# A change to a kernel

A Trainium2 kernel in raw Bass. Each change is traced through the code before it is run; then its result is given, and at the end why.

## The inputs

From the reference program:

~~~python
D_MODEL = 1024
BATCH = 1
SEQ = 1024
DEPTH = 2
PE_DIM = 256
HEAD_DIM = 64
ROPE_THETA = 10000.0
ATT_WIDTH = 3 * D_MODEL // 8
ATT_HEADS = ATT_WIDTH // HEAD_DIM
Q_RANK = D_MODEL // 4
IDX_HEADS = 8
IDX_DIM = 64
TOPK_MAX = 256
Q_BLOCK = 128
RWKV_WIDTH = 3 * D_MODEL // 8
RWKV_HEADS = RWKV_WIDTH // HEAD_DIM
DECAY_RANK = 64
ICLR_RANK = 64
GATE_RANK = 128
GN_EPS = 64e-5
POOL_WINDOWS = (2, 4, 8, 16)
POOL_WIDTH = D_MODEL - ATT_WIDTH - RWKV_WIDTH
POOL_GROUP = POOL_WIDTH // len(POOL_WINDOWS)
A_SIZES = (Q_RANK, HEAD_DIM, HEAD_DIM, IDX_DIM, IDX_HEADS)
B_SIZES = (RWKV_WIDTH, RWKV_WIDTH, RWKV_WIDTH, DECAY_RANK, ICLR_RANK, GATE_RANK)
A_COLS = sum(A_SIZES)
B_COLS = sum(B_SIZES)
N_IN = A_COLS + B_COLS + POOL_WIDTH
MIX_WIDTH = ATT_WIDTH + RWKV_WIDTH + POOL_WIDTH
D_FF = 4 * D_MODEL
ALPHA = (2 * DEPTH) ** 0.25
BETA = (8 * DEPTH) ** -0.25
LN_EPS = 1e-5
RMS_EPS = 1e-6
kernel_name = 'hymba_dsa_rwkv7_pool_deepnorm'
~~~

The reference program's inputs, by name, type and shape:

~~~text
x: float32 [1, 1024, 1024]
p: float32 [2, 1, 1024, 256]
positions: int32 [1, 1024]
ln_emb_g: float32 [1024]
ln_emb_b: float32 [1024]
w_in: float32 [2, 1024, 2120]
w_uq: float32 [2, 256, 384]
w_uqi: float32 [2, 256, 512]
attn_norm_g: float32 [2, 384]
rwkv_mu: float32 [2, 1408]
rwkv_w0: float32 [2, 384]
rwkv_w2: float32 [2, 64, 384]
rwkv_a0: float32 [2, 384]
rwkv_a2: float32 [2, 64, 384]
rwkv_g2: float32 [2, 128, 384]
rwkv_k_k: float32 [2, 384]
rwkv_k_a: float32 [2, 384]
rwkv_r_k: float32 [2, 6, 64]
rwkv_lnx_g: float32 [2, 384]
rwkv_lnx_b: float32 [2, 384]
pool_w: float32 [2, 4, 64, 64]
pool_scale: float32 [2, 256]
w_out: float32 [2, 1024, 1024]
ln1_g: float32 [2, 1024]
ln1_b: float32 [2, 1024]
mlp_w1: float32 [2, 1024, 4096]
mlp_w2: float32 [2, 4096, 1024]
pe_proj: float32 [2, 256, 1024]
pe_gate: float32 [2, 1024, 1024]
pe_gate_b: float32 [2, 1024]
ln2_g: float32 [2, 1024]
ln2_b: float32 [2, 1024]
~~~

## The kernel

This version passes the check below. Parts that the changes do not touch are left out, as marked.

~~~python
from contextlib import ExitStack
import numpy as np
import concourse.bass as bass
from concourse import mybir
F32 = mybir.dt.float32
F32R = mybir.dt.float32r
I32 = mybir.dt.int32
ALU = mybir.AluOpType
ACT = mybir.ActivationFunctionType
ds = bass.ds
P = 128
DM = 1024
S = 1024
DEPTH = 2
KT = DM // P
HALF = 512
NB = S // P
HD = 64
NH = 6
NP = NH // 2
IH = 8
# ... lines 22 to 33 left out
DECAY = float(np.exp(-0.5))
# ... lines 35 to 41 left out
ZW = 18
CQ0, CQ1, KIK, KIKSW, VAIW, PZ0, PZ1, WA, GL = range(9)
R0, K0, V0 = 9, 12, 15
BR, BK, BV, BW, BG = 0, 3, 6, 9, 10
B_OF = {WA: BW, GL: BG, **{R0 + i: BR + i for i in range(3)}, **{K0 + i: BK + i for i in range(3)},
# ... lines 47 to 66 left out
W_LAYER = ZW + N_WOUT + N_GATE + N_MLP
MLP0 = ZW + N_WOUT + N_GATE
GAP_SLOTS = [(MLP0 - 1 - i) % RING for i in range(GAP)]
assert W_LAYER % RING == 0 and MLP0 % RING == 0 and N_F % RING == 0 and 2 * FT == KT
ATTENTION = [("s", 0), ("s", 1), ("lg", 2), ("lg", 3), ("pt", 0), ("pt", 1), ("pv", 0), ("s", 2), ("pv", 1), ("s", 3),
             ("lg", 4), ("lg", 5), ("pt", 2), ("pt", 3), ("pv", 2), ("s", 4), ("pv", 3), ("s", 5), ("lg", 6), ("lg", 7),
             ("pt", 4), ("pt", 5), ("pv", 4), ("pv", 5), ("fin", 0)]
ROUNDS = TOPK // 8
HEAD_START = 4
TOP_ORDER = [3, 4, 5, 6, 7, 2]
ATT_AT = {b: i for i, b in enumerate([0, 1] + TOP_ORDER)}
SLOT = {b: i % 2 for b, i in ATT_AT.items()}
Z_HALVES = {3: 4, 4: 4, 5: 5, 6: 5, 7: 6, 2: 2}
def attention_items(b, lg=None):
    items = [("lg", lg, 0), ("lg", lg, 1)] if lg else []
    return items + [(what, lg if what == "lg" else b, h) for what, h in ATTENTION if what != "lg" or lg]
def columns(item):
    kind, b, _ = item
    keys = (b + 1) * P
    return {"z": KT * HALF, "lg": keys, "s": keys, "pt": keys // 4, "pv": keys, "iq": 16 * P, "q": 12 * P}.get(kind, 0)
def spread_in(items, extra):
    out, k, done, whole = [], 0, 0, sum(columns(item) for item in items)
    for item in items:
        while k < len(extra) and (2 * k + 1) * whole <= 2 * done * len(extra):
            out.append(extra[k])
            k += 1
# ... lines 93 to 98 stand in the diff
    z = early + [item for item in z if item not in early]
    first, second, last = TOP_ORDER[0], TOP_ORDER[1], TOP_ORDER[-1]
    plan = z[:4] + [("iq", first, 0), z[4], ("q", 0, 0)] + z[5:7]
# ... lines 102 to 108 stand in the diff
    for b in TOP_ORDER:
        items = attention_items(before[b], after.get(b))
        n = Z_HALVES[b]
        items = [z[at]] + spread_in(items, z[at + 1:at + n - 1]) + [z[at + n - 1]]
        at += n
        if after.get(b) in after:
# ... lines 115 to 125 stand in the diff
        self.full, self.free = full, free
        self.n = len(uses)
        self.at = {u: i for i, u in enumerate(uses)}
        loud = [u for u in uses if u not in silent]
        self.n_full = len(loud)
        self.at_full = {u: i for i, u in enumerate(loud)}
        assert len(self.at) == self.n
    def before(self, turn, use):
        return turn * self.n + (self.at[use] + 1)
    def written(self, turn, use):
        return turn * self.n_full + (self.at_full[use] + 1)
    def read(self, turn, use):
        return turn * self.n + (self.at[use] + 2)
def trunk(nc, xT, pT, pos, w_in, w_uq, w_lr, w_pool, w_out, w_gate, w_pe, w_1, w_2, par, emb, con1, con2, out):
    cs_dram = nc.dram_tensor("cs_scratch", (2, P, S), F32, kind="Internal").ap()
    with ExitStack() as ctx:
        def sb(name, shape, scope=ctx, dt=F32):
            return scope.enter_context(nc.sbuf_tensor(name, shape, dt))
        def sem(name):
            return ctx.enter_context(nc.semaphore(name))
# ... lines 146 to 151 left out
        def par_col(name, i):
            return PAR[:, PCOL[name] + i:PCOL[name] + i + 1]
        ident, block_ones, mean_ones, causal = cc("ident"), cc("block"), cc("mean"), cc("causal")
# ... lines 155 to 167 left out
        BZ = sb("BZ", [P, 11, S])
# ... lines 169 to 173 left out
        VT = sb("VT", [P, NB, 72], m)
        IW = sb("IW", [P, NB, IH], m)
        UQ = sb("UQ", [P, 14, 2, P], m)
        SC = sb("SC", [P, 2, S], m)
        WK = sb("WK", [P, 2, S], m)
        R = sb("R", [P, 2, S], m)
# ... lines 180 to 187 left out
        SM = sb("SM", [P, NB, NH], m)
# ... lines 189 to 255 left out
        BK_ = [banks[0][:, :], banks[1][:, :], banks[2][:, :], banks[3][:, :], wide1[:, 0:HALF], wide1[:, HALF:],
               wide2[:, 0:HALF], wide2[:, HALF:]]
        WIDE = [wide1, wide2]
        NARROW = [BK_[2], BK_[3]]
        w_landed = [sem(f"w_landed{i}") for i in range(RING)]
        w_used = sem("w_used")
        tables_landed, uqi_landed, uq_landed = sem("tables_landed"), sem("uqi_landed"), sem("uq_landed")
        par_landed, dup_landed, rwkv_landed, pe_landed = (
            sem(n) for n in ("par_landed", "dup_landed", "rwkv_landed", "pe_landed"))
        x_landed = [sem(f"x_landed{i}") for i in range(2)]
        pos_landed, con_landed, cs_stored, out_stored = (
            sem(n) for n in ("pos_landed", "con_landed", "cs_stored", "out_stored"))
        met = sem("met")
        passed = sem("passed")
# ... lines 270 to 272 left out
        cos_ready, cs_ready = sem("cos_ready"), sem("cs_ready")
        ln_sq_later = sem("ln_sq_later")
        ln_mu, ln_xc, ln_sq, ln_sqf, ln_var, ln_std, ln_xn, ln_out = (
            sem(n) for n in ("ln_mu", "ln_xc", "ln_sq", "ln_sqf", "ln_var", "ln_std", "ln_xn", "ln_out"))
        plan = mix_plan()
        wide_uses, narrow_uses = ([], []), []
        for kind, b, h in plan:
            if kind in ("lg", "s", "pt"):
                wide_uses[h % 2].append((kind, b, h))
            elif kind == "rms":
                for c in range(3):
                    wide_uses[c % 2].append(("o", c))
            elif kind in ("vt", "iq", "q") or (kind == "pv" and h == 0):
                narrow_uses.append((kind, b))
# ... lines 287 to 296 stand in the diff
        prep_seq = [("n", 0), ("a", 0), ("e", 0), ("a", 1), ("e", 1), ("a", 2), ("e", 2)] + \
                   [("w", i) for i in range(3)] + [("p", i) for i in range(2)]
        for n, u in enumerate(prep_seq):
            for hf in range(2):
                prep_uses[2 * (n % 2) + hf].append(u)
        prep = [Bank(sem(f"prep_full{i}"), sem(f"prep_free{i}"), prep_uses[i]) for i in range(4)]
        prep_no = {u: n % 2 for n, u in enumerate(prep_seq)}
        tanh_done, key_sq, key_norm = (sem(n) for n in ("tanh_done", "key_sq", "key_norm"))
# ... lines 305 to 315 left out
        rb = [Bank(sem(f"rw_full{i}"), sem(f"rw_free{i}"), loop_uses[i]) for i in range(8)]
        px_ones, exps_ready, v_staged, r_copied, tilde_ready, masked, decay_used, seeds_ready = (
            sem(n) for n in ("px_ones", "exps_ready", "v_staged", "r_copied", "tilde_ready", "masked", "decay_used",
# ... lines 319 to 335 left out
        post_full, post_vector, post_scalar = (sem(n) for n in ("post_full", "post_vector", "post_scalar"))
        y_rstd = sem("y_rstd")
        y_sq, y_scaled, y_affine, bonus_in, bonus_half = (
            sem(n) for n in ("y_sq", "y_scaled", "y_affine", "bonus_in", "bonus_half"))
        def post_bank(use, hf):
            return BK_[2 * (post_seq.index(use) % 4) + hf]
        def post_written(e, L, use, hf):
            e.wait_ge(post_full, L * (2 * len(post_seq)) + (2 * post_seq.index(use) + hf + 1))
        def post_read(e, L, use, hf):
            order, count = (by_vector, post_vector) if use in by_vector else (by_scalar, post_scalar)
            e.wait_ge(count, L * (2 * len(order)) + (2 * order.index(use) + hf + 1))
        N_DENSE = FT + KT
        D_USES = (N_WOUT + KT + FB * N_DENSE) // 2
        d_full = [sem(f"d_full{i}") for i in range(4)]
        d_free = [sem(f"d_free{i}") for i in range(4)]
        pe_full = [sem(f"pe_full{i}") for i in range(4)]
        pe_free = [sem(f"pe_free{i}") for i in range(4)]
        gate_ready, relu_h, square_ready, high_ready, low_ready, w_high = (
            sem(n) for n in ("gate_ready", "relu_h", "square_ready", "high_ready", "low_ready", "w_high"))
        w_low, high_x, low_x = sem("w_low"), sem("high_x"), sem("low_x")
        m_high, m_low = sem("m_high"), sem("m_low")
# ... lines 357 to 372 left out
        def settle(e):
            e.sem_inc(passed, 1)
# ... lines 375 to 381 left out
        def _(e):
            e.dma_start(C1[:, :], con1).then_inc(con_landed, 16)
            e.dma_start(EMB[:, :], emb).then_inc(con_landed, 16)
            e.dma_start(BZ[:, 0, :].bitcast(I32), pos.broadcast_to([P, S])).then_inc(pos_landed, 16)
# ... lines 386 to 396 left out
            with e.Fori(0, DEPTH) as L:
# ... lines 398 to 406 left out
                for hf in range(2):
                    e.wait_ge(kik_done, L * 2 + (hf + 1))
# ... lines 409 to 425 left out
                for i in range(ZW + RING, MLP0 - GAP):
                    weight_block(L, i)
                    if i == ZW + N_WOUT + 1:
                        e.wait_ge(d_full[3], L * D_USES + N_WOUT // 2)
                        settle(e)
# ... lines 431 to 442 left out
        def _(e):
# ... lines 444 to 453 left out
                        e.matmul(BK_[6 + hf], mean_ones, SQ[:, 2 * hf + kt % 2, :], start=kt == 0, stop=kt == KT - 1)\
                         .then_inc(ln_sqf, 1)
            e.sem_inc(w_used, RING)
            for b in zbank + wide + [narrow] + prep + rb:
                e.sem_inc(b.free, 1)
            for s in d_free + pe_free:
                e.sem_inc(s, 1)
            e.sem_inc(relu_used, 2)
            e.wait_ge(con_landed, 32)
            layer_norm(0, x_landed)
            e.drain().then_inc(met, 1)
            def ring_wait(L, i):
                e.wait_ge(w_landed[i % RING], L * landed_per_layer(i % RING) + landed_before(i))
            def z_half(L, i, hf):
# ... lines 468 to 471 left out
                e.wait_ge(zbank[hf].free, zbank[hf].before(L, i))
# ... lines 473 to 476 left out
                mm.then_inc((zbank[0].full, w_used)[hf], 1)
# ... lines 478 to 486 left out
            def logits(L, b, h):
                n, w, lo = (b + 1) * P, h % 2, HD * (h % 2)
                if h == 0:
                    e.wait_ge(narrow.free, narrow.read(L, ("iq", b)))
                e.wait_ge(wide[w].free, wide[w].before(L, ("lg", b, h)))
                for c in range(0, n, HALF):
                    c1 = min(n, c + HALF)
                    mm = e.matmul(WIDE[w][:, c:c1], IQ[lo:lo + HD, h // 2, :], IK2[lo:lo + HD, c:c1],
                                  start=True, stop=True)
                mm.then_inc(wide[w].full, 1)
            def attention(L, what, b, h):
                n, w, lo = (b + 1) * P, h % 2, HD * (h % 2)
                if what == "s":
                    if h == 0:
                        e.wait_ge(narrow.free, narrow.read(L, ("q", b)))
                    e.wait_ge(wide[w].free, wide[w].before(L, (what, b, h)))
# ... lines 503 to 506 left out
                    mm.then_inc(wide[w].full, 1)
                elif what == "pt":
                    e.wait_ge(wide[w].free, wide[w].before(L, (what, b, h)))
                    e.wait_ge(probs_ready, L * (NB * NH) + (ATT_AT[b] * NH + h + 1))
                    for kt in range(b + 1):
                        mm = e.transpose(WIDE[w][:, kt * P:(kt + 1) * P], PB[:, w, kt * P:(kt + 1) * P], ident)
                    mm.then_inc(wide[w].full, 1)
                else:
                    if h == 0:
                        e.wait_ge(narrow.free, narrow.before(L, ("pv", b)))
                    e.wait_ge(wide[w].free, wide[w].read(L, ("pt", b, h)))
# ... lines 518 to 523 left out
            def was_read(T, bank, use):
                e.wait_ge(rb[bank].free, rb[bank].read(T, use))
# ... lines 526 to 712 left out
            with e.Fori(0, DEPTH) as L:
                for kind, b, h in plan:
                    if kind == "z":
                        z_half(L, b, h)
                    elif kind == "iq":
# ... lines 718 to 720 left out
                        if b in (TOP_ORDER[0], NB // 2):
                            hf = b // (NB // 2)
                            e.wait_ge(zbank[hf].free, zbank[hf].read(L, CQ1))
# ... lines 724 to 728 left out
                    elif kind == "vt":
                        e.wait_ge(zbank[b].free, zbank[b].read(L, VAIW))
# ... lines 731 to 739 left out
                    elif kind == "rms":
                        e.wait_ge(rms_done, L + 1)
                        for c in range(3):
                            w = c % 2
                            e.wait_ge(wide[w].free, wide[w].before(L, ("o", c)))
                            for t in range(NB):
                                mm = e.transpose(WIDE[w][:, t * P:(t + 1) * P], OT[:, t, 2 * c:2 * c + 2, :], ident)
                            mm.then_inc(wide[w].full, 1)
# ... lines 748 to 839 left out
        def _(e):
            def layer_norm(u, gain=None, offset=None, dst=None, high=None, between=None):
# ... lines 842 to 851 left out
                for n in range(2 * KT):
                    hf, kt = n // KT, n % KT
                    if high is not None:
                        e.wait_ge(ln_out, u * 16 + (n + 1))
                        e.activation(high[:, kt, hs(hf)], Y[:, kt, hs(hf)], ACT.Copy).then_inc(high_x, 1)
                    else:
                        e.wait_ge(ln_xn, u * 16 + (n + 1))
                        e.activation(dst[:, kt, hs(hf)], Y[:, kt, hs(hf)], ACT.Identity, bias=offset(kt),
                                     scale=gain(kt)).then_inc(ln_out, 1)
            def tables():
# ... lines 862 to 865 left out
                for j in range(2):
                    e.wait_ge(cos_ready, j + 1)
                    e.dma_start(cs_dram[j], BZ[:, 4 + j, :]).then_inc(cs_stored, 16)
# ... lines 869 to 871 left out
            def attention(L, what, b, h):
                n, w, seq = (b + 1) * P, h % 2, ATT_AT[b] * NH + h
                if what == "s":
                    e.wait_ge(max_ready, L * (NB * NH) + (seq + 1))
                    e.activation(PB[:, w, 0:n], PB[:, w, 0:n], ACT.Exp, bias=NM[:, b, h:h + 1],
                                 scale=HD ** -0.5, accum_out=SM[:, b, h:h + 1]).then_inc(probs_ready, 1)
                else:
                    e.wait_ge(wide[w].full, wide[w].written(L, (what, b, h)))
                    if seq >= 2:
                        e.wait_ge(pv_done, L * (NB * NH) + (seq - 1))
                    e.activation(PT[:, w, 0:b + 1, :], WIDE[w][:, 0:n].rearrange("p (k q) -> p k q", q=P),
                                 ACT.Copy).then_inc(wide[w].free, 1)
            def exps(t):
                sl = tile_columns(t)
                for p in range(NP):
                    e.activation(PX[:, p, :, 1:CH + 1], LP[:, p, sl].rearrange("p (c t) -> p c t", c=2), ACT.Exp,
                                 scale=-DECAY).then_inc(exps_ready, 1)
                e.activation(PI[:, :, :], LP[:, :, sl], ACT.Exp, scale=DECAY).then_inc(exps_ready, 1)
            def stage_v(t):
                e.activation(VS[:, :, :], BZ[:, BV:BV + 3, tile_columns(t)], ACT.Copy).then_inc(v_staged, 1)
            def rwkv_tile(T, t, more):
                def copy(bank, use, dst, src):
                    e.wait_ge(rb[bank].full, rb[bank].written(T, use))
                    e.activation(dst, src, ACT.Copy).then_inc(rb[bank].free, 1)
# ... lines 896 to 901 left out
                e.activation(GT[:, :, :], AR[:, :, 1, :], ACT.Copy).then_inc(r_copied, 1)
# ... lines 903 to 925 left out
                sl = tile_columns(t)
                for c in range(2):
                    e.wait_ge(rb[4 + c].full, rb[4 + c].written(T, f"Y{c}"))
                    e.activation(LP[:, :, sl][:, :, chunk(c)],
                                 BK_[4 + c][:, 3 * HD:6 * HD].rearrange("p (a t) -> p a t", a=3), ACT.Copy)\
                     .then_inc(rb[4 + c].free, 1)
            with e.Fori(0, DEPTH) as L:
                for kind, b, h in plan:
                    if kind == "z" and b not in (KIK, KIKSW):
                        if b in (CQ0, CQ1):
                            dst = A3[:, b - CQ0, :]
                        elif b == VAIW:
                            dst = PT[:, 0, :, :].rearrange("p k q -> p (k q)")
                        elif b in (PZ0, PZ1):
                            dst = PZ[:, b - PZ0, :]
                        else:
                            dst = BZ[:, B_OF[b], :]
                        if h == 0:
                            e.wait_ge(zbank[0].full, zbank[0].written(L, b))
                        else:
                            e.wait_ge(w_used, L * W_LAYER + (RING + b + 1))
                        e.activation(dst[:, hs(h)], BK_[h], ACT.Copy).then_inc(zbank[h].free, 1)
                    elif kind == "lg":
                        n, w = (b + 1) * P, h % 2
# ... lines 950 to 955 stand in the diff
                        e.wait_ge(par_landed, L * 16 + 16)
                        e.wait_ge(sumsq_ready, L + 1)
                        e.activation(SD[:, :], SS[:, :], ACT.Sqrt, bias=RMS_EPS, scale=1.0 / (NH * HD))\
                         .then_inc(rms_std, 1)
                        for c in range(3):
                            w = c % 2
                            e.wait_ge(wide[w].full, wide[w].written(L, ("o", c)))
                            e.activation(A3[:, c, :], WIDE[w][:, :], ACT.Copy, scale=par_col("ag", c))\
                             .then_inc(wide[w].free, 1)
                meet(e, L, 0)
                for i in range(NP):
                    for hf in range(2):
                        e.activation(T1[:, i, hs(hf)], BZ[:, BK + i, hs(hf)], ACT.Square, scale=par_col("kk", i))\
                         .then_inc(key_sq, 1)
                e.activation(BZ[0:HD, BW, :], BZ[0:HD, BW, :], ACT.Tanh).then_inc(tanh_done, 1)
                for what, i in prep_seq:
# ... lines 972 to 974 left out
                    for hf in range(2):
# ... lines 976 to 978 left out
                        if what == "w":
                            ins = e.activation(LP[:, i, hs(hf)], ps, ACT.Sigmoid, bias=par_col("w0", i))
                        elif what == "a":
                            ins = e.activation(KA[:, i, hs(hf)], ps, ACT.Sigmoid, bias=par_col("a0", i))
                        elif what == "n":
# ... lines 984 to 1006 left out
                for i in range(NP):
                    e.wait_ge(y_scaled, L * 3 + (i + 1))
                    e.activation(LP[:, i, :], LP[:, i, :], ACT.Identity, bias=par_col("lb", i),
                                 scale=par_col("lg", i)).then_inc(y_affine, 1)
                meet(e, L, 2)
                def split_high(L, i, f=0):
# ... lines 1013 to 1023 left out
                    e.activation(WH[:, split_seq(i) % 2, :, :], WR[:, i % RING, :, :], ACT.Copy).then_inc(w_high, 1)
                split_high(L, ZW)
                for kt in range(KT):
                    e.activation(MH[:, kt, :], mixed[kt], ACT.Copy).then_inc(m_high, 1)
# ... lines 1028 to 1032 left out
                for mt in range(KT):
                    if 0 < mt < KT - 1:
                        split_high(L, ZW + N_WOUT + mt + 1)
                    for hf in range(2):
                        b = 2 * (mt % 2) + hf
                        e.wait_ge(d_full[b], L * D_USES + ((N_WOUT + mt) // 2 + 1))
                        e.activation(RB[:, b, :], BK_[b], ACT.Sigmoid, bias=par_col("gb", mt)).then_inc(gate_ready, 1)
                with e.Fori(0, FB) as f:
                    split_high(L, MLP0, f)
                    for j in range(FT):
# ... lines 1043 to 1048 left out
                        for hf in range(2):
                            b = 2 * (n % 2) + hf
                            e.wait_ge(square_ready, L * (2 * FT * FB) + f * (2 * FT) + (2 * j + hf + 1))
                            e.activation(HH[:, j, hs(hf)], RB[:, b, :], ACT.Copy).then_inc(high_ready, 1)
                    for j in range(FT + 1, N_F):
                        split_high(L, MLP0 + j, f)
                layer_norm(L * 2 + 2, lambda kt: par_col("l2g", kt), lambda kt: par_col("l2b", kt), X)
                meet(e, L, 3)
        @block.gpsimd
        def _(e):
            def layer_norm(u):
                for kt in range(KT):
                    e.wait_ge(ln_xc, u * 16 + (KT + kt + 1))
                    if kt >= 2:
                        e.wait_ge(ln_sqf, u * 16 + (KT + kt - 1))
                    if not isinstance(u, int):
                        settle(e)
                    y = Y[:, kt, hs(1)]
# ... lines 1067 to 1090 stand in the diff
                    else:
                        e.memset(dst[:, 0:POOL_HALO], 0.0)
                        e.tensor_copy(dst[:, POOL_HALO:POOL_HALO + 1], z[:, 0:1])
                        e.tensor_tensor(dst[:, POOL_HALO + 1:n], z[:, 1:HALF], z[:, 0:HALF - 1], ALU.add)
                    e.drain()
                    valid = 1
                    for step in (2,) if j == 0 else (2, 4, 8):
                        src, dst, valid = dst, src, valid + step
                        e.tensor_tensor(dst[:, valid:n], src[:, valid:n], src[:, valid - step:n - step], ALU.add)
                        e.drain()
                    first = 0
                    for lo, win in ((0, src), (HD, dst)):
                        q = slice(lo, lo + HD)
                        if hf == 0:
                            first = 16
                            e.tensor_tensor(win[q, POOL_HALO:POOL_HALO + first], win[q, POOL_HALO:POOL_HALO + first],
                                            C1[q, CC["invc"] + 16 * j:CC["invc"] + 16 * (j + 1)], ALU.mult)
                        e.tensor_scalar(win[q, POOL_HALO + first:n], win[q, POOL_HALO + first:n],
                                        C1[q, CC["invw"] + j:CC["invw"] + j + 1], None, ALU.mult)
                        e.drain()
                        e.tensor_tensor(z[q, hs(hf)], win[q, POOL_HALO:n], z[q, hs(hf)], ALU.subtract)
                        e.drain()
            def tilde(T, t):
                sl = tile_columns(t)
# ... lines 1115 to 1117 left out
                for k, src, px in ((0, KK[:, :, sl], slice(0, CH)), (1, BZ[:, BR:BR + 3, sl], slice(1, CH + 1))):
# ... lines 1119 to 1121 left out
                e.tensor_tensor(BT[:, :, :], KA[:, :, sl], PI[:, :, :], ALU.mult).then_inc(tilde_ready, 1)
                e.tensor_tensor(KTL[:, :, :], BZ[:, BK:BK + 3, sl], PI[:, :, :], ALU.mult).then_inc(tilde_ready, 1)
# ... lines 1124 to 1129 left out
            def rwkv_tile(T, t, more):
                am = AM[:, :, 0, :]
                for lo, hi, banks in ((0, 4, ((0, "hE"), (1, "hO"))), (4, 6, ((2, "aE"), (3, "aO")))):
                    for bank, use in banks:
                        e.wait_ge(rb[bank].free, rb[bank].read(T, use))
                    settle(e)
# ... lines 1136 to 1140 left out
                    e.tensor_tensor(TT[:, hh, :], TT[:, hh, :], spread(i64, hi - lo), ALU.add)\
# ... lines 1142 to 1144 left out
                if more:
                    e.wait_ge(rb[5].full, rb[5].written(T, "tA"))
                    e.wait_ge(r_copied, T + 1)
                    settle(e)
                    tilde(T + 1, t + 1)
            with e.Fori(0, DEPTH) as L:
                e.wait_ge(par_landed, L * 16 + 16)
# ... lines 1152 to 1158 stand in the diff
                        e.tensor_tensor(WK[:, w, 0:n], WK[:, w, 0:n], SC[:, w, 0:n], ALU.subtract)
# ... lines 1160 to 1173 stand in the diff
                tilde(L * NB, 0)
                with e.Fori(0, NB - 1) as t:
                    rwkv_tile(L * NB + t, t, True)
                rwkv_tile(L * NB + (NB - 1), NB - 1, False)
                for i in range(NP):
                    e.wait_ge(bonus_half, L * 3 + (i + 1))
                    settle(e)
                    e.tensor_tensor(G3[:, i, :], G3[:, i, :], BZ[:, BK + i, :], ALU.mult).then_inc(bonus_in, 1)
                meet(e, L, 2)
                def split_low(i, f=0):
                    s = split_seq(i) % 2
                    e.wait_ge(w_high, L * N_SPLIT + f * N_F + (split_seq(i) + 1))
                    e.tensor_tensor(WL[:, s, :, :], WR[:, i % RING, :, :], WH[:, s, :, :].bitcast(F32), ALU.subtract)
                    e.drain().then_inc(w_low, 1)
                    e.drain().then_inc(w_used, 1 + GAP * (i == MLP0 - GAP - 1))
                for i in range(ZW, MLP0 - GAP):
                    split_low(i)
                    if i == ZW + N_WOUT + 1:
# ... lines 1192 to 1198 left out
        def _(e):
            def layer_norm(u, between=None, affine=None, high_before=0):
                for hf in range(2):
                    e.wait_ge(ln_mu, u * 2 + (hf + 1))
                    for kt in range(KT):
                        e.tensor_tensor(Y[:, kt, hs(hf)], Y[:, kt, hs(hf)], BK_[4 + hf], ALU.subtract)\
# ... lines 1205 to 1235 left out
            def reduced_angle(j, quarter):
                e.tensor_scalar(BZ[:, 2, :], BZ[:, 1, :], 1 / TWO_PI, quarter, ALU.mult, ALU.add)
                e.drain()
                e.tensor_scalar(BZ[:, 2, :], BZ[:, 2, :], MAGIC, None, ALU.add)
                e.drain()
                e.tensor_scalar(BZ[:, 2, :], BZ[:, 2, :], MAGIC, None, ALU.subtract)
                e.drain()
                e.scalar_tensor_tensor(BZ[:, 3, :], BZ[:, 2, :], -C1F, BZ[:, 1, :], ALU.mult, ALU.add)
                e.drain()
                e.scalar_tensor_tensor(BZ[:, 3, :], BZ[:, 2, :], -C2F, BZ[:, 3, :], ALU.mult, ALU.add)
                e.drain()
                e.scalar_tensor_tensor(BZ[:, j, :], BZ[:, 2, :], -C3F, BZ[:, 3, :], ALU.mult, ALU.add)
                e.drain()
                if quarter:
                    e.tensor_scalar(BZ[:, j, :], BZ[:, j, :], float(np.pi / 2), None, ALU.add)
                    e.drain()
                e.tensor_scalar(BZ[:, j, :], BZ[:, j, :], PI_SAFE, -PI_SAFE, ALU.min, ALU.max)
# ... lines 1253 to 1261 left out
            def rotate(L, use, dst, n):
                b = use[1]
                q = slice(b * P, (b + 1) * P)
                ps = [NARROW[i][:, 0:n * P].rearrange("p (a t) -> p a t", a=n) for i in range(2)]
                e.wait_ge(narrow.full, narrow.written(L, use))
                e.tensor_tensor(dst[:, :, :], ps[0], spread(CT[:, q], n), ALU.mult)
# ... lines 1268 to 1292 stand in the diff
                if i < ROUNDS - 1:
                    e.drain()
                else:
                    e.drain().then_inc(topk_done, 1)
            def maximum(L, b, h):
                n, w = (b + 1) * P, h % 2
                bias = WK[:, SLOT[b], 0:n] if b else causal
                if h == 0 and b != TOP_ORDER[-1]:
                    e.wait_ge(bias_ready, L * N_BIAS + (ATT_AT[b] + 1))
                e.wait_ge(wide[w].full, wide[w].written(L, ("s", b, h)))
                settle(e)
                e.tensor_tensor_reduce(out=PB[:, w, 0:n], in0=WIDE[w][:, 0:n], in1=bias, scale=1.0,
                                       scalar=-3e38, op0=ALU.add, op1=ALU.max, accum_out=MX[:, b, h:h + 1])\
                 .then_inc(wide[w].free, 1)
# ... lines 1307 to 1309 left out
            def finish_attention(L, b):
                e.wait_ge(pv_done, L * (NB * NH) + NH * (ATT_AT[b] + 1))
# ... lines 1312 to 1317 left out
                e.tensor_tensor_reduce(out=T2[:, 0:3, :].rearrange("p a t -> p (a t)"), in0=o, in1=o, scale=1.0,
                                       scalar=0.0, op0=ALU.mult, op1=ALU.add, accum_out=SS[:, b:b + 1])
# ... lines 1320 to 1329 left out
            def mask_seeds(T, g):
# ... lines 1331 to 1335 left out
                e.tensor_tensor(TI[:, g::2, :], TI[:, g::2, :], spread(i64, 3), ALU.add).then_inc(rb[2 + g].free, 1)
            def rwkv_tile(T, more):
# ... lines 1338 to 1341 left out
                for i in lv:
                    for g in range(2):
                        full(T, g, ("XE", "XO")[g] + str(i))
                        e.tensor_tensor(XS[:, g::2, :], heads3(g, 0), spread(i64, 3), ALU.add).then_inc(rb[g].free, 1)
# ... lines 1346 to 1363 left out
            with e.Fori(0, DEPTH) as L:
                e.wait_ge(tables_landed, L * 32 + 32)
                for kind, b, h in plan:
                    if kind == "z" and b in (KIK, KIKSW):
                        if h == 0:
                            e.wait_ge(zbank[0].full, zbank[0].written(L, b))
                        else:
                            e.wait_ge(w_used, L * W_LAYER + (RING + b + 1))
                        e.tensor_tensor(PB[:, b - KIK, hs(h)], BK_[h], (CT, ST)[b - KIK][:, hs(h)], ALU.mult)\
                         .then_inc(zbank[h].free, 1)
                        if b == KIKSW:
                            q = hs(h)
                            e.drain()
                            e.tensor_tensor(A3[0:HD, 2, q], PB[0:HD, 0, q], PB[0:HD, 1, q], ALU.add)
                            e.tensor_tensor(IK2[HD:P, q], PB[HD:P, 0, q], PB[HD:P, 1, q], ALU.add)
                            e.drain().then_inc(kik_done, 1)
                    elif kind == "iq":
                        rotate(L, (kind, b), IQ, 4)
                    elif kind == "q":
                        rotate(L, (kind, b), QT, 3)
                    elif kind == "vt":
                        e.wait_ge(narrow.full, narrow.written(L, (kind, b)))
                        k = slice(4 * b, 4 * (b + 1))
# ... lines 1387 to 1396 stand in the diff
                        work, n = WK[:, SLOT[b], 0:(b + 1) * P], (b + 1) * P
                        e.tensor_tensor(work, work, SC[:, SLOT[b], 0:n], ALU.subtract)
                        e.drain()
                        e.tensor_scalar(work, work, 0.0, BIG, ALU.is_equal, ALU.mult)
                        e.drain()
                    elif kind == "s":
                        maximum(L, b, h)
                    elif kind == "fin":
                        finish_attention(L, b)
                    elif kind == "rms":
# ... lines 1407 to 1421 left out
                for hf in range(2):
                    e.wait_ge(prep[2 * n + hf].free, prep[2 * n + hf].read(L, ("n", 0)))
# ... lines 1424 to 1426 left out
                for i in range(NP):
# ... lines 1428 to 1433 left out
                    for hf in range(2):
                        e.wait_ge(prep[2 * n + hf].free, prep[2 * n + hf].read(L, ("a", i)))
# ... lines 1436 to 1440 left out
                for i in range(NP):
                    n = prep_no[("w", i)]
                    for hf in range(2):
                        e.wait_ge(prep[2 * n + hf].free, prep[2 * n + hf].read(L, ("w", i)))
# ... lines 1445 to 1453 left out
                def centre(i):
                    for hf in range(2):
                        post_written(e, L, ("mean", i), hf)
                        e.scalar_tensor_tensor(LP[:, i, hs(hf)], post_bank(("mean", i), hf), -1.0 / HD,
                                               LP[:, i, hs(hf)], ALU.mult, ALU.add).then_inc(post_vector, 1)
# ... lines 1459 to 1503 left out
                for mt in range(KT):
                    for hf in range(2):
# ... lines 1506 to 1510 left out
                        e.scalar_tensor_tensor(Y[:, mt, hs(hf)], Y[:, mt, hs(hf)], ALPHA, RST[:, hf, :],
                                               ALU.mult, ALU.add).then_inc(d_free[b], 1)
                with e.Fori(0, FB) as f:
                    for j in range(FT):
# ... lines 1515 to 1519 left out
                        for hf in range(2):
                            b = 2 * (n % 2) + hf
                            e.wait_ge(high_ready, L * (2 * FT * FB) + f * (2 * FT) + (2 * j + hf + 1))
                            e.tensor_tensor(HL[:, j, hs(hf)], RB[:, b, :], HH[:, j, hs(hf)].bitcast(F32),
                                            ALU.subtract).then_inc(low_ready, 1)
                            e.drain().then_inc(d_free[b], 1)
                    for i in range(KT):
                        n = N_WOUT + KT + FT + i
                        for hf in range(2):
                            b = 2 * (n % 2) + hf
                            e.wait_ge(d_full[b], L * D_USES + f * (N_DENSE // 2) + (n // 2 + 1))
                            e.tensor_tensor(Y[:, i, hs(hf)], Y[:, i, hs(hf)], BK_[b], ALU.add).then_inc(d_free[b], 1)
# ... lines 1532 to 1548 left out
    before, upto = same & (i[:, None] < i[None]), same & (i[:, None] <= i[None])
# ... lines 1550 to 1558 left out
def kernel(**inputs):
# ... lines 1560 to 1564 left out
    def blocks(w, kt, cols):
        L, _, M = w.shape
# ... lines 1567 to 1584 left out
    mu = a["rwkv_mu"]
    mu = _np.concatenate([mu[:, 0:1152], mu[:, 1152:1280], mu[:, 1280:1408]], 1)
# ... lines 1587 to 1620 left out
~~~

## The check

Each version is built for the chip and then run in the instruction-level simulator with its race detector on. The run must end, and the outputs must be finite and agree with the reference within bounds. A version can fail by a data race, a semaphore race, a deadlock, NaN or inf, wrong values, a read of memory that it has not written, or a refusal by the build. The simulator fills memory that was never written with NaN and refuses most reads of bytes that still belong to an earlier tile.

## Change 1, to the kernel above

~~~diff
--- before.py
+++ after.py
@@ -93,6 +93,9 @@
         out.append(item)
         done += columns(item)
     return out + extra[k:]
+SHIFT_PARTS = 6
+def shift_parts(tiles):
+    return [("shift", i, part) for i in tiles for part in (range(2) if i in (PZ0, PZ1) else range(SHIFT_PARTS))]
 def mix_plan():
     z = [("z", i, hf) for i in range(ZW) for hf in range(2)]
     early = [("z", i, 0) for i in range(4)] + [("z", 0, 1), ("z", 1, 1), ("z", 4, 0)]
@@ -102,7 +105,7 @@
     at = 10
     plan += [z[7], ("vt", 0, 0)] + spread_in(attention_items(0, first), z[8:at])
     plan += [("vt", 1, 0), ("iq", second, 0), ("q", 1, 0)]
-    shifted = 5
+    shifted, waiting = 5, []
     def whole_blocks():
         return [i for i in range(ZW) if ("z", i, 1) in z[:at]]
     before, after = dict(zip(TOP_ORDER, [1] + TOP_ORDER)), dict(zip(TOP_ORDER, TOP_ORDER[1:]))
@@ -115,11 +118,12 @@
             items.append(("iq", after[after[b]], 0))
         items.append(("q", b, 0))
         rounds = [("round", b, i) for i in range(ROUNDS)]
-        plan += items[:1] + rounds[:HEAD_START] + spread_in(items[1:], rounds[HEAD_START:])
+        items = items[:1] + rounds[:HEAD_START] + spread_in(items[1:], rounds[HEAD_START:])
+        plan += spread_in(items, shift_parts(waiting))
         plan.append(("bias", b, 0))
-        plan += [("shift", i, 0) for i in range(shifted, len(whole_blocks()))]
+        waiting = range(shifted, len(whole_blocks()))
         shifted = len(whole_blocks())
-    plan += z[at:] + attention_items(last) + [("shift", i, 0) for i in range(shifted, ZW)] + [("rms", 0, 0)]
+    plan += z[at:] + attention_items(last) + shift_parts([*waiting, *range(shifted, ZW)]) + [("rms", 0, 0)]
     return plan
 class Bank:
     def __init__(self, full, free, uses, silent=()):
@@ -287,10 +291,11 @@
         zbank = [Bank(sem(f"z_full{i}"), sem(f"z_free{i}"), list(range(ZW))) for i in range(2)]
         wide = [Bank(sem(f"wide_full{i}"), sem(f"wide_free{i}"), wide_uses[i]) for i in range(2)]
         narrow = Bank(sem("narrow_full"), sem("narrow_free"), narrow_uses, [("pv", b) for b in range(NB)])
-        kik_done, relu_used, topk_done, bias_ready = (
-            sem(n) for n in ("kik_done", "relu_used", "topk_done", "bias_ready"))
+        kik_done, relu_used, scores_ready, topk_done, bias_ready = (
+            sem(n) for n in ("kik_done", "relu_used", "scores_ready", "topk_done", "bias_ready"))
         max_ready, probs_ready, pv_done, sumsq_ready, rms_std, rms_done = (
             sem(n) for n in ("max_ready", "probs_ready", "pv_done", "sumsq_ready", "rms_std", "rms_done"))
+        weights_ready, weighted = sem("weights_ready"), sem("weighted")
         NTOP = NB - FIRST_TOPK
         N_BIAS = NB - 1
         prep_uses = [[], [], [], []]
@@ -950,6 +955,16 @@
                         e.wait_ge(wide[w].full, wide[w].written(L, ("lg", b, h)))
                         e.wait_ge(relu_used, L * (NTOP * IH) + (TOP_ORDER.index(b) * IH + h + 1))
                         e.activation(R[:, w, 0:n], WIDE[w][:, 0:n], ACT.Relu).then_inc(wide[w].free, 1)
+                        if h == 0:
+                            e.wait_ge(weights_ready, L * 2 + (1 + b // (NB // 2)))
+                            if ATT_AT[b] >= 4:
+                                e.wait_ge(bias_ready, L * N_BIAS + (ATT_AT[b] - 1))
+                            settle(e)
+                        e.drain()
+                        to = R[:, w, 0:n] if h else SC[:, SLOT[b], 0:n]
+                        e.activation(to, R[:, w, 0:n], ACT.Copy, scale=IW[:, b, h:h + 1]).then_inc(weighted, 1)
+                        if h == 0:
+                            e.drain().then_inc(relu_used, 1)
                     elif kind in ("s", "pt"):
                         attention(L, kind, b, h)
                     elif kind == "rms":
@@ -1067,24 +1082,31 @@
                     e.tensor_tensor(SQ[:, 2 + kt % 2, :], y, y, ALU.mult).then_inc(ln_sq_later, 1)
             layer_norm(0)
             meet(e, 0, -1)
-            def shift(tile, mu):
+            def shift(tile, mu, part):
                 d = SHT[:, 0, 0:HALF]
-                e.tensor_tensor(d, tile[:, HALF - 1:S - 1], tile[:, HALF:S], ALU.subtract)
-                e.drain()
-                e.tensor_scalar(d, d, mu, None, ALU.mult)
-                e.drain()
-                e.tensor_tensor(tile[:, HALF:S], tile[:, HALF:S], d, ALU.add)
-                e.drain()
-                e.tensor_scalar(d[:, 0:1], tile[:, 0:1], -1.0, None, ALU.mult)
-                e.tensor_tensor(d[:, 1:HALF], tile[:, 0:HALF - 1], tile[:, 1:HALF], ALU.subtract)
-                e.drain()
-                e.tensor_scalar(d, d, mu, None, ALU.mult)
-                e.drain()
-                e.tensor_tensor(tile[:, 0:HALF], tile[:, 0:HALF], d, ALU.add)
-                e.drain()
-            def pool(j):
+                if part == 0:
+                    e.tensor_tensor(d, tile[:, HALF - 1:S - 1], tile[:, HALF:S], ALU.subtract)
+                elif part in (1, 4):
+                    e.tensor_scalar(d, d, mu, None, ALU.mult)
+                elif part == 2:
+                    e.tensor_tensor(tile[:, HALF:S], tile[:, HALF:S], d, ALU.add)
+                elif part == 3:
+                    e.tensor_scalar(d[:, 0:1], tile[:, 0:1], -1.0, None, ALU.mult)
+                    e.tensor_tensor(d[:, 1:HALF], tile[:, 0:HALF - 1], tile[:, 1:HALF], ALU.subtract)
+                else:
+                    e.tensor_tensor(tile[:, 0:HALF], tile[:, 0:HALF], d, ALU.add)
+                e.drain()
+            def scores(L, b, h):
+                n, sl, w = (b + 1) * P, SLOT[b], h % 2
+                e.wait_ge(weighted, L * (NTOP * IH) + (TOP_ORDER.index(b) * IH + h + 1))
+                settle(e)
+                e.tensor_tensor(SC[:, sl, 0:n], SC[:, sl, 0:n], R[:, w, 0:n], ALU.add).then_inc(relu_used, 1)
+                e.drain()
+                if h == IH - 1:
+                    e.tensor_tensor(SC[:, sl, b * P:n], SC[:, sl, b * P:n], causal, ALU.add).then_inc(scores_ready, 1)
+            def pool(j, part):
                 z, n = PZ[:, j, :], POOL_HALO + HALF
-                for hf in (1, 0):
+                for hf in (1 - part,):
                     src, dst = SHT[:, 0, :], SHT[:, 1, :]
                     if hf == 1:
                         e.tensor_tensor(dst[:, 1:n], z[:, S - n + 1:S], z[:, S - n:S - 1], ALU.add)
@@ -1152,7 +1174,7 @@
                 settle(e)
                 e.memset(WK[:, 1, 0:P], 0.0).then_inc(bias_ready, 1)
                 e.tensor_copy(WK[:, 1, P:2 * P], causal).then_inc(bias_ready, 1)
-                for kind, b, _ in plan:
+                for kind, b, part in plan:
                     if kind == "bias" and b != TOP_ORDER[-1]:
                         n, w = (b + 1) * P, SLOT[b]
                         e.wait_ge(topk_done, L * NTOP + (TOP_ORDER.index(b) + 1))
@@ -1160,14 +1182,16 @@
                         e.drain()
                         e.tensor_scalar(WK[:, w, 0:n], WK[:, w, 0:n], 0.0, BIG, ALU.is_equal, ALU.mult)\
                          .then_inc(bias_ready, 1)
-                    elif kind == "shift" and b in B_OF:
-                        for hf in range(2):
-                            e.wait_ge(zbank[hf].free, zbank[hf].read(L, b))
-                        shift(BZ[:, B_OF[b], :], par_col("mu", B_OF[b]))
+                    elif kind == "lg" and part:
+                        scores(L, b, part)
                     elif kind == "shift":
-                        for hf in range(2):
-                            e.wait_ge(zbank[hf].free, zbank[hf].read(L, b))
-                        pool(b - PZ0)
+                        if part == 0:
+                            for hf in range(2):
+                                e.wait_ge(zbank[hf].free, zbank[hf].read(L, b))
+                        if b in B_OF:
+                            shift(BZ[:, B_OF[b], :], par_col("mu", B_OF[b]), part)
+                        else:
+                            pool(b - PZ0, part)
                 meet(e, L, 0)
                 meet(e, L, 1)
                 e.wait_ge(px_ones, L + 1)
@@ -1268,25 +1292,13 @@
                 e.tensor_tensor(T2[:, 0:n, :], ps[1], spread(ST[:, q], n), ALU.mult)
                 e.drain()
                 e.tensor_tensor(dst[:, :, :], dst[:, :, :], T2[:, 0:n, :], ALU.add).then_inc(narrow.free, 1)
-            def scores(L, b, h):
-                n, s, w = (b + 1) * P, SLOT[b], h % 2
-                if h == 0 and ATT_AT[b] >= 4:
-                    e.wait_ge(bias_ready, L * N_BIAS + (ATT_AT[b] - 1))
-                e.wait_ge(wide[w].free, wide[w].read(L, ("lg", b, h)))
-                if h == 0:
-                    e.tensor_scalar(SC[:, s, 0:n], R[:, w, 0:n], IW[:, b, h:h + 1], None, ALU.mult)\
-                     .then_inc(relu_used, 1)
-                else:
-                    e.scalar_tensor_tensor(SC[:, s, 0:n], R[:, w, 0:n], IW[:, b, h:h + 1], SC[:, s, 0:n],
-                                           ALU.mult, ALU.add).then_inc(relu_used, 1)
-                e.drain()
-                if h == IH - 1:
-                    e.tensor_tensor(SC[:, s, b * P:n], SC[:, s, b * P:n], causal, ALU.add)
-                    e.drain()
             def topk_round(L, b, i):
                 n, s = (b + 1) * P, SLOT[b]
                 work = WK[:, s, 0:n]
                 src = work if i else SC[:, s, 0:n]
+                if i == 0:
+                    e.wait_ge(scores_ready, L * NTOP + (TOP_ORDER.index(b) + 1))
+                    settle(e)
                 e.max(M8[:, :], src)
                 e.drain()
                 e.match_replace(work, M8[:, :], src, BIG)
@@ -1387,10 +1399,8 @@
                         e.tensor_copy(VT[:, k, :], NARROW[0].rearrange("p (k c) -> p k c", k=4)[:, :, 0:72])\
                          .then_inc(narrow.free, 1)
                         e.drain()
-                        e.tensor_scalar(IW[:, k, :], VT[:, k, HD:HD + IH], IH ** -0.5 * HD ** -0.5, None, ALU.mult)
-                        e.drain()
-                    elif kind == "lg":
-                        scores(L, b, h)
+                        e.tensor_scalar(IW[:, k, :], VT[:, k, HD:HD + IH], IH ** -0.5 * HD ** -0.5, None, ALU.mult)\
+                         .then_inc(weights_ready, 1)
                     elif kind == "round":
                         topk_round(L, b, h)
                     elif kind == "bias" and b == TOP_ORDER[-1]:
~~~

### Trace

1. The hunks in order.
- `SHIFT_PARTS`, `shift_parts`: plan items `("shift", i, part)`, 2 parts for PZ tiles and 6 for the others.
- `mix_plan`: the shifts of tiles finished in one iteration are spread over the next one (`waiting`).
- New semaphores `scores_ready`, `weights_ready`, `weighted`.
- Scalar `lg`: after Relu into `R[:, w]`, a Copy scaled by `IW` into R, or into `SC` for h=0. It increments `weighted`, and for h=0 also `relu_used`.
- GpSimd: `shift` and `pool` split by part. New `scores` adds R into SC, increments `relu_used` for h=1..7 and increments `scores_ready` at h=7.
- GpSimd plan loop: dispatches `lg` with h>0 and the parts.
- Vector: `scores` removed, `topk_round` 0 waits on `scores_ready`, `vt` increments `weights_ready`.

2. Shift parts. After iteration b, `waiting = range(shifted, len(whole_blocks()))`, and the tail issues `[*waiting, *range(shifted, ZW)]`. Starting at 5, each tile 5..17 appears once. `spread_in` keeps the order of the extras, so parts of one tile stay consecutive among shifts and `SHT` never serves two tiles at once. `columns` returns 0 for "round" and "shift", so placement is well defined. Parts 0..5 equal the old sequence, each ending in `e.drain()`; part 3 writes two disjoint pieces of d. For `pool`, `(1 - part,)` gives half 1 and then half 0, as before. Between parts GpSimd may run `scores` or bias, which touch SC, R and WK, not SHT. The `zbank` waits sit at part 0 and cover both halves. This closes.

3. Slots. ATT_AT: 0:0, 1:1, 3:2, 4:3, 5:4, 6:5, 7:6, 2:7. SLOT: 3→0, 4→1, 5→0, 6→1, 7→0, 2→1. Scalar now writes `SC[:, SLOT[b]]` at h=0. For b=5 it first waits `bias_ready >= L*7 + 3`, which is the bias of 3, the last reader of SC slot 0. For b=6 the value is 4 (bias 4), for b=7 it is 5 and for b=2 it is 6. Blocks 3 and 4 are the first users of their slots in a layer, and `meet(e, L, 0)` and later meets stand between layers. SC is covered.

4. IW. Vector writes `IW[:, k, :]` with `weights_ready`. Scalar waits `L*2 + 1` for b=3 and b=2, and `L*2 + 2` for 4..7. Each value names the vt item that wrote that half. The operand `IW[:, b, h:h+1]` is a [P,1] scale, legal for ScalarE.

5. Relu to Copy on Scalar is a same-engine read after write with `e.drain()` between, and a drain waits for the engine to go idle. Copy to GpSimd: `scores(b,h)` waits `weighted >= L*48 + idx*8 + h + 1`, all from Scalar in order. For h=1 this also covers the Copy of h=0 that wrote SC. GpSimd operands are all SBUF, so the PSUM prohibition is not met. The SC chain from h to h+1 has a drain, and the causal add follows one too.

6. Top-k. Round 0 waits `scores_ready >= L*6 + idx + 1`, six increments per layer, one per block. Does it deadlock? All `lg` of block b precede its rounds in the plan, and GpSimd's `scores(b,7)` precedes the bias of b. Scalar's (5,0) waits for bias 3, which comes at the end of the previous plan iteration. No cycle appears in the printed lines.

7. `relu_used` now has two incrementing engines. It starts at 2. Scalar at use k waits for `k + 1`, so k-1 uses must be finished. Formerly Vector made all increments in order, and the wait proved uses 0..k-2.
- b=3, h=0 and 1 (k=0,1): values 1 and 2, met by the initial 2.
- b=3, h=2: value 3, met by Scalar's own h=0 increment; R[0] was read by Scalar itself.
- b=3, h=3: value 4, needs GpSimd's h=1, the reader of R[1]. Correct.
- b=3, h=7: value 8 needs 2+6, that is h=0 and GpSimd h=1..5. Correct.

8. Block 4. At h=0 (k=8), value 9 is 2 + Scalar's (3,0) + GpSimd (3,1)..(3,6). R[0] was last read by (3,6), so it is free. Scalar then executes `e.drain().then_inc(relu_used, 1)` for (4,0). At h=1 (k=9) the wait is for 10: 2 initial, 2 from Scalar, 6 from GpSimd. GpSimd's (3,7) is not needed, because the increment of (4,0) stands in for it. Yet (3,7) reads `R[:, 1, 0:512]`, and Scalar's next instruction is Relu into `R[:, 1, 0:640]`.

9. Does another line order `scores(3,7)` before Scalar's (4,0) or (4,1)? `bias_ready` is waited only `if ATT_AT[b] >= 4`, and ATT_AT[4]=3. `weights_ready` comes from Vector's `vt`. Vector's first wait tied to (3,7) is `topk_round(3, 0)`. The plan puts vt 1, `("iq", 4)`, `("q", 1)` before those rounds, and TensorE's logits for 4 need only the iq rotation, `kik_done` with the `dup_landed` copies behind it, and wide banks freed by Scalar after block 0's pt. `z[10]` is ("z", 5, 0), read by Scalar. `maximum(0, ...)` uses the early memset's `bias_ready`. `pv_done` is TensorE's. Nothing printed leads through GpSimd's (3,7). `settle` increments `passed` and waits on nothing in the lines shown.

10. Later blocks. Scalar (5,0) waits for bias 3, which GpSimd issues after `scores(4,7)` and its drain, before the h=0 increment. The same holds for 6, 7 and 2. At b=3 in layer 1, the meets separate it from the previous layer. So block 4 alone is open, in both layers.

11. How it shows. The two increments of `relu_used`, GpSimd's for (3,7) and Scalar's for (4,0), have no order, and `>= L*48 + 10` can be met by either one. In likely timing, Scalar still has pt(0,4), pt(0,5) and a z copy, so (3,7) often finishes first and values stay right. The unordered increments are present on every schedule. The R[1] overlap is their consequence and needs a late GpSimd.

12. Ranking: certain on every schedule is the ambiguous count on `relu_used`; second is the write-after-read on R[1]. Numerics, space and operand rules give no earlier failure. The forecast is that the detector reports a semaphore race around Scalar's lg (4,1) wait, with a data race as the nearest alternative.

Verdict before the run: it fails with a semaphore race (chance of passing: 10 in 100).

### Result

The version failed with a data race.

~~~text
RaceCondition: Single-core race (core 0)
WRITE(R) without proper synchronization with prior op READ(R) which is Pool instruction #22, but this WRITE is only synchronized with Pool instructions through #21.
Prior Instruction I-7563 :  PL TensorTensor out=[dt.float32@SC_set:[[2048, 128], [1, 512]]] in=[dt.float32@SC_set:[[2048, 128], [1, 512]], dt.float32@R_set+1024:[[2048, 128], [1, 512]]] op=AluOpType.add  update:S[relu_used]++1
Current Instruction I-5886 : ACT Activation wait:S[relu_used]>=R[Activation_tmp_5883] out=[dt.float32@R_set+1024:[[2048, 128], [1, 640]]] in=[dt.float32@wide2_set:[[1024, 128], [1, 640]], 0, 1, 0] func=ActivationFunctionType.Relu  update:S[wide_free1]++1
~~~

## Trying a fix

Step 8 found this: the read I-7563 is GpSimd's `scores(3, 7)` on `R[:, 1]`, the write I-5886 is Scalar's 640-column Relu of (4,1), and the `relu_used` wait is filled by Scalar's own h=0 increment. The repair counts only GpSimd's seven reads per block.

~~~diff
--- before.py
+++ after.py
@@ -954,5 +954,5 @@
                         n, w = (b + 1) * P, h % 2
                         e.wait_ge(wide[w].full, wide[w].written(L, ("lg", b, h)))
-                        e.wait_ge(relu_used, L * (NTOP * IH) + (TOP_ORDER.index(b) * IH + h + 1))
+                        e.wait_ge(relu_used, L * (NTOP * (IH - 1)) + (TOP_ORDER.index(b) * (IH - 1) + h + (h < 2)))
                         e.activation(R[:, w, 0:n], WIDE[w][:, 0:n], ACT.Relu).then_inc(wide[w].free, 1)
                         if h == 0:
@@ -965,5 +965,5 @@
                         e.activation(to, R[:, w, 0:n], ACT.Copy, scale=IW[:, b, h:h + 1]).then_inc(weighted, 1)
                         if h == 0:
-                            e.drain().then_inc(relu_used, 1)
+                            e.drain()
                     elif kind in ("s", "pt"):
                         attention(L, kind, b, h)
~~~

With the initial 2, block index k waits for 7k+1, 7k+2, 7k+2, 7k+3 up to 7k+7. So (4,1) needs 9, which includes GpSimd's (3,7); h=2 reuses `R[:, 0]`, last read by Scalar itself. After the start only GpSimd increments, in order. Each wait names an earlier plan item, so no cycle appears. The remaining risk is a fault the first one hid, in the split shifts or left-out lines. Chance of passing: 87 in 100.

The patched version passed the check.

The run confirms that the reported data race is gone once GpSimd alone counts the reads, and the check found no other fault; the patched version was not run on a chip. The patch cures the fault. Each wait now asks for exactly the reads of GpSimd that its half of R needs, except at h=2, where it only repeats the value already waited for at h=1. So the patch adds no spare order and gives up no part of the change. No other printed place needs the same mend.

## Why change 1 failed

A release count by itself protects a buffer only if the value waited for cannot be reached without the reader's increment or another one that can come only after the read is complete. That follows from the code; the Trainium skill's architecture page calls unsynchronised access to the same memory by independent engines a real hazard. Before the change Vector made every increment after the first 2, in use order, so 10 included the eighth use. On a chip a late Pool would add block 4's values into block 3's scores (not run).

The trace in hindsight. Steps 8 and 9 reached the reported pair. Step 11 errs in "can be met by either one". Scalar's increment for (4,0) stands ahead of the (4,1) wait in Scalar's own stream, and the Trainium skill's PSUM page gives ScalarE's queue as strict FIFO. At that wait Scalar's two increments are already in, so 10 guarantees six from Pool and no more: it is short by one.

Step 11 also says that the R[1] overlap "needs a late GpSimd". Wrong values need that, but the missing order between read and write is there on every schedule, which is what the detector reported. Step 12 ranked it second for want of that distinction.

The report names one fault. The patched version has neither the mixed counter nor the overlap.

The counts in steps 3, 4, 7 and 10 hold on recount.

To carry over. When a release counter changes from one incrementing engine to two, recompute for each wait how many increments of the reader's engine it guarantees, especially at the first uses of the next block. If the waiting engine's own increments precede the wait in its queue, subtract them. Unless another wait orders the missing read before the write, as the `bias_ready` wait does from block 5 on, a shortfall leaves the buffer open to a data race on every schedule, even where likely timing keeps the values right.
